# A change to a kernel

A Trainium2 kernel in raw Bass. Each change is traced through the code before it is run; then its result is given, and at the end why.

## The inputs

From the reference program:

~~~python
D_MODEL = 1024
BATCH = 1
SEQ = 1024
DEPTH = 1
N_MIXERS = 2
N_META = 16
CHUNK = 64
FRONT_PAD = CHUNK - N_META
MLSTM_HEADS = 4
MLSTM_DQK = 128
MLSTM_DV = 256
GLA_HEADS = 4
GLA_DK = 128
GLA_DV = 256
GLA_GATE_RANK = 16
GLA_TAU = 16.0
N_GROUPS = 4
EXPERTS_PER_GROUP = 8
N_EXPERTS = N_GROUPS * EXPERTS_PER_GROUP
TOP_K = 2
D_EXPERT = 512
MOE_BLOCK = 128
DEEPNORM_ALPHA = (2.0 * DEPTH) ** 0.25
DEEPNORM_BETA = (8.0 * DEPTH) ** -0.25
LN_EPS = 1e-5
NEG = -1e30
kernel_name = "hybrid_mlstm_gla_hier_moe_deepnorm"
~~~

The reference program's inputs, by name, type and shape:

~~~text
x: float32 [1, 1024, 1024]
meta_tokens: float32 [16, 1024]
l0_w_in: float32 [1024, 3080]
l0_b_gates: float32 [8]
l0_head_norm_w: float32 [1024]
l0_w_out: float32 [1024, 1024]
l0_ln1_g: float32 [1024]
l0_ln1_b: float32 [1024]
l0_w_group: float32 [1024, 4]
l0_b_group: float32 [4]
l0_w_router: float32 [1024, 32]
l0_b_router: float32 [32]
l0_w_gate: float32 [32, 1024, 512]
l0_w_up: float32 [32, 1024, 512]
l0_w_down: float32 [32, 512, 1024]
l0_ln2_g: float32 [1024]
l0_ln2_b: float32 [1024]
l1_w_in: float32 [1024, 3088]
l1_w_gate_up: float32 [16, 512]
l1_b_gate: float32 [512]
l1_head_norm_w: float32 [1024]
l1_w_out: float32 [1024, 1024]
l1_ln1_g: float32 [1024]
l1_ln1_b: float32 [1024]
l1_w_group: float32 [1024, 4]
l1_b_group: float32 [4]
l1_w_router: float32 [1024, 32]
l1_b_router: float32 [32]
l1_w_gate: float32 [32, 1024, 512]
l1_w_up: float32 [32, 1024, 512]
l1_w_down: float32 [32, 512, 1024]
l1_ln2_g: float32 [1024]
l1_ln2_b: float32 [1024]
~~~

## The kernel

This version passes the check below. Parts that the changes do not touch are left out, as marked.

~~~python
import concourse.bass as bass
from concourse import mybir
F32 = mybir.dt.float32
F32R = mybir.dt.float32r
BF16 = mybir.dt.bfloat16
I32 = mybir.dt.int32
U32 = mybir.dt.uint32
ALU = mybir.AluOpType
ACT = mybir.ActivationFunctionType
AX = mybir.AxisListType.X
P = 128
D = 1024
# ... lines 13 to 15 left out
NT = T // P
# ... lines 17 to 27 left out
NE = 32
# ... lines 29 to 32 left out
EXTRA = 16
ITEMS = NE + EXTRA
# ... lines 35 to 44 left out
NL = GPAD + NE
def wait(eng, sem, value):
    if isinstance(value, int) and value <= 0:
        return
    eng.wait_ge(sem, value)
def tile_cols(m):
    return slice(NMETA + m * P, NMETA + (m + 1) * P)
def halves(p):
    return slice(p * HALF, (p + 1) * HALF)
def build(nc, hcat, w_in, b_gates, head_norm_w, w_out, ln1_g, ln1_b, w_group, b_group, w_router,
# ... lines 55 to 63 left out
    cursor = [base]
    offsets = {}
    def at(name, shape, dt=F32):
        n = 1
        for s in shape[1:]:
            n *= s
        t = nc.alloc_sbuf_tensor_at(name, list(shape), dt, offset=cursor[0])
        offsets[name] = cursor[0]
        cursor[0] += (n * (2 if dt == BF16 else 4) + 31) // 32 * 32
        assert cursor[0] <= nc.sbuf_usable_end, (name, cursor[0])
        return t
# ... lines 75 to 106 left out
    lst = at("lst", [P, 2, 6])
    lmv = at("lmv", [P, 2, 4])
# ... lines 109 to 111 left out
    r_iota = at("r_iota", [P, P])
# ... lines 113 to 115 left out
    tokrow = at("tokrow", [P, ITEMS], I32)
    dstrow = at("dstrow", [P, ITEMS], I32)
    eidx = at("eidx", [1, ITEMS], I32)
    npm1 = at("npm1", [1, 4], I32)
# ... lines 120 to 126 left out
    slots = cursor[0]
    whi = [at(f"whi{s}", [P, PIECE], F32R) for s in range(2)]
    wlo = [at(f"wlo{s}", [P, PIECE], F32R) for s in range(2)]
    x_at = cursor[0]
    xhi = at("xhi", [P, KC, TA], F32R)
    xlo = at("xlo", [P, KC, TA], F32R)
    work = cursor[0]
# ... lines 134 to 136 left out
    xt_at = cursor[0]
    xt = [at(f"xt{i}", [P, D]) for i in range(2)]
    stage = [at(f"stage{i}", [P, 512]) for i in range(3)]
    gate_at = cursor[0]
# ... lines 141 to 144 left out
    cursor[0] = gate_at
    xtm = at("xtm", [NMETA, D])
    cursor[0] = xt_at
    cm_part = [at(f"cm_part{i}", [H, T], BF16) for i in range(3)]
    cursor[0] = offsets["gT"]
    wi = at("wi", [H, T])
    cursor[0] = offsets["aT"]
    wi_part = [at(f"wi_part{i}", [H, T], BF16) for i in range(2)]
    cursor[0] = xt_at + 3 * T * 2
    wi_part.append(at("wi_part2", [H, T], BF16))
    raw_out = [raw[1], nc.alloc_sbuf_tensor_at("raw_out1", [P, PIECE], F32, offset=offsets["wlo1"])]
    cursor[0] = offsets["raw0"]
# ... lines 157 to 163 left out
    assert cursor[0] <= offsets["stage0"]
    cursor[0] = offsets["stage0"]
    g1 = at("g1", [P, D])
# ... lines 167 to 169 left out
    qsT = at("qsT", [P, H, P])
    ks = at("ks", [P, H, P])
    r_kn = at("r_kn", [P, 4, NT, 2])
    r_eq = at("r_eq", [P, NT, 2, EXTRA], BF16)
    def over(t, name, shape, dt=F32):
        return nc.alloc_sbuf_tensor_at(name, list(shape), dt, offset=offsets[t])
    hres = [over(f"qkT{i}", f"hres{i}", [P, D]) for i in range(2)]
    z1 = [over(f"osig{i}", f"z1_{i}", [P, D]) for i in range(2)]
    h1t = [over(f"vext{i}", f"h1t{i}", [P, D]) for i in range(2)]
    h1T = over("cst", "h1T", [P, KC, P])
    cursor[0] = x_at
# ... lines 181 to 183 left out
    assert cursor[0] <= work
    cursor[0] = offsets["raw0"]
# ... lines 186 to 195 left out
    cursor[0] = offsets["cm_rows"]
# ... lines 197 to 200 left out
    r_oh = at("r_oh", [P, NT, 2, NE], BF16)
    r_a = at("r_a", [P, NT, NE], BF16)
    r_acum = at("r_acum", [P, NT + 1, NE], BF16)
    r_rank = at("r_rank", [P, NT, 2])
    r_pen = at("r_pen", [P, GROUPS])
    r_in = at("r_in", [P, NE])
    r_ex = at("r_ex", [P, 3, NE])
    assert cursor[0] <= offsets["hnw"]
    r_rhsx = [over("r_oh", f"r_rhsx{i}", [P, 2, NT, 2, EXTRA], BF16)[:, i] for i in range(2)]
    cursor[0] = offsets["qsT"]
    r_ohr = [at(f"r_ohr{i}", [P, 2, P], BF16) for i in range(2)]
    r_rhs = [at(f"r_rhs{i}", [P, 2, 2, NE], BF16) for i in range(2)]
    r_junk = at("r_junk", [P, 2, NE])
    r_t1 = at("r_t1", [P, NE])
    r_big = at("r_big", [P, NE])
# ... lines 216 to 232 stand in the diff
    g2, b2 = ln2_gb[:, 0, :], ln2_gb[:, 1, :]
    diags = nc.alloc_sbuf_tensor_at("diags", [P, 11, P], F32, offset=offsets["wlo0"] + 2 * D * 4)
    BY_PE = (1, 3, 4, 6, 7)
    SUM_BANK = {1: (0, 1), 3: (2, 3), 4: (4, 7), 6: (5, 6), 7: (0, 1)}
# ... lines 237 to 242 left out
    LIST_COLS = slice(0, NE)
    RANK_COLS = slice(64, 64 + NE)
    COUNT_COLS = slice(128, 128 + NE)
    CC_COLS = slice(384, 384 + NL)
    S = {}
# ... lines 248 to 266 left out
    scattered = [sem(f"scattered{s}") for s in range(2)]
    rows_landed = [sem(f"rows_landed{n}") for n in range(NT)]
    names = """wg_in small_in xm_landed ln1_in consts xT_mm x_hi x_lo wg_hi wg_lo wo_hi wo_lo grow_mm grow_cp
        gtok_mm g_cols g_logs b_mm aT_mm m_rows mb_mm g_arg gate_exp
# ... lines 271 to 277 stand in the diff
    N = {n: sem(n) for n in names}
    gate_w = w_gate.rearrange("e (p k) n -> e p (k n)", k=KC)
    up_w = w_up.rearrange("e (p k) n -> e p (k n)", k=KC)
    down_w = w_down.rearrange("e (p k) n -> e p (k n)", k=FC)
# ... lines 282 to 297 left out
    def _(sp):
        vec = lambda v, n: v.rearrange("(a n) -> a n", a=1).to_broadcast([n, v.shape[0]])
# ... lines 300 to 306 left out
        for part in range(4):
            c = slice(part * 1024, (part + 1) * 1024)
# ... lines 309 to 338 left out
        def load_residual(i):
            if i < 2:
                sp.wait_ge(N["qs_done"], 7 + i)
                sp.wait_ge(N["kx_mm"], 8)
# ... lines 343 to 351 stand in the diff
        sp.wait_ge(N["lo_done"], lo_count(4))
        load_qk(0)
        load_qk(1)
        sp.wait_ge(N["wi_in"], 48)
# ... lines 356 to 367 left out
        sp.dma_start(g1[:], vec(ln1_g, P)).then_inc(N["ln1_in"], 16)
# ... lines 369 to 371 left out
        for c in range(2, NT):
            load_qk(c)
            load_o(c)
            if c == 5:
                sp.wait_ge(N["cc_out"], 16)
                sp.dma_start(cgb[:].rearrange("p a n -> p (a n)"), cc_dram.rearrange("(o a) n -> o (a n)", o=1).to_broadcast([P, 2 * NL])).then_inc(N["cc_in"], 16)
# ... lines 378 to 380 left out
        load_residual(1)
        sp.wait_ge(N["wo_lo"], KC)
        load_expert(0, 0, 0)
        for i in range(2, NT):
# ... lines 385 to 400 stand in the diff
                load_expert(j, e, 1)
                load_expert(i * 2 + (2 + par), expert_of(i * 2 + (2 + par)), 0)
                load_expert(j, e, 2)
        j = pairs_m1 * 2 + 1
        e = expert_of(j)
        load_expert(j, e, 1)
        load_expert(j, e, 2)
        sp.wait_ge(N["g_mm"], pairs_m1 * 4 + 4)
# ... lines 409 to 413 left out
        for s in range(2):
            sp.wait_ge(scattered[s], pairs_m1 * 16 + 16)
# ... lines 416 to 425 left out
        for q in range(2):
            sp.wait_ge(N["f_out"], NT + q)
            c = slice(q * 512, (q + 1) * 512)
# ... lines 429 to 431 left out
    def _(pool):
# ... lines 433 to 452 left out
        g.iota(r_iota[:].bitcast(I32), [[1, P]], base=0, channel_multiplier=0)
# ... lines 454 to 457 left out
        g.tensor_copy(r_iota[:], r_iota[:].bitcast(I32))
# ... lines 459 to 480 left out
        last.then_inc(N["ones_ready"], 1)
        last_token, last_row = pool.to_reg(T - 1), pool.to_reg(2 * T - 1)
        def gather(j, b):
            if isinstance(j, int):
# ... lines 485 to 490 stand in the diff
                g.tensor_copy(rows, tokrow[:, bass.ds(j, 1)]).then_inc(tix_ready[b], 2)
                pool.wait_ge(N["xgT_mm"], (j - 1) * 2)
                pool.wait_ge(tix_ready[b], j - b + 2)
                pool.sem_inc(N["pool_passed"], 1)
            g.indirect_dma_start(xg[b][:], None, h1_dram[0:T, :], bass.IndirectOffsetOnAxis(rows.bitcast(U32), 0),
                                 bounds_check=last_token, oob_is_err=False).then_inc(gathered[b], 16)
        def scatter(j, b):
            jj = slice(j, j + 1) if isinstance(j, int) else bass.ds(j, 1)
            wait(pool, scattered[b], (j - b) * 8)
            g.tensor_copy(dix[b][:], dstrow[:, jj]).then_inc(dix_ready[b], 2)
            wait(pool, N["y_cp"], j * 2 + 2)
            wait(pool, dix_ready[b], j - b + 2)
# ... lines 503 to 520 stand in the diff
        for j in range(4):
            scatter(pairs_m2 * 2 + j, j % 2)
    @block.scalar
    def _(act):
        a = nc.scalar
# ... lines 526 to 532 left out
        def hi_first(part):
            act.wait_ge(first_landed[part], 16)
            c = slice(part * 1024, (part + 1) * 1024)
            a.activation(whi[0][:, c], raw[0][:, c], ACT.Copy).then_inc(N["hi_done"], 1)
        def wo_hi(q, ks_):
            act.wait_ge(out_landed[q], 16)
            act.wait_ge(N["v_mm"], len(VU) - 1 + q)
            for k in ks_:
                c = slice(k * 512, (k + 1) * 512)
                a.activation(whi[q][:, c], raw_out[q][:, c], ACT.Copy, scale=hnw[:, k:k + 1]).then_inc(N["wo_hi"], 1)
        def x_hi(n):
            for q in (2 * n, 2 * n + 1):
                half = q % 2
                act.wait_ge(N["xT_mm"], q + 1)
                a.activation(xhi[:, 4 * half:4 * half + 4, tile_cols(n)], ps[4 + q % 4][:].rearrange("p (k t) -> p k t", k=4), ACT.Copy).then_inc(N["x_hi"], 1)
# ... lines 548 to 630 left out
        def logit_constants():
            act.wait_ge(N["cc_mm"], 1)
            a.activation(ccs[:], ps[N_BANK[0]][0:2, CC_COLS], ACT.Copy).then_inc(N["cc_cp"], 1)
            for k in range(KC):
                last = a.activation(wgr[:, k, :], wgr[:, k, :], ACT.Copy, scale=gbc[:, k, 0:1])
            last.then_inc(N["wg_scaled"], 1)
            act.wait_ge(N["cc_cp"], 1)
            act.dma_start(cc_dram, ccs[:]).then_inc(N["cc_out"], 16)
# ... lines 639 to 663 left out
        def h1_store(i):
            act.wait_ge(N["h1_done"], i + 1)
            act.dma_start(h1_dram[i * P:(i + 1) * P, :], h1t[i % 2][:]).then_inc(h1_stored[i % 2], 16)
# ... lines 667 to 673 left out
        def hi_expert(j, k, p):
            wait(act, ex_landed[k][p], j * 16 + 16)
            if k == 0:
                wait(act, N["g_mm"], j * 2 + (p - 1))
            elif k == 1:
                wait(act, N["u2_mm"], j * 2 + (p - 1))
            else:
                wait(act, N["y2_mm"], j * 3 + (p - 1))
            a.activation(whi[k][:, halves(p)], raw_e[k][:, halves(p)], ACT.Copy).then_inc(e_hi[k], 1)
# ... lines 683 to 688 left out
        def silu(j):
            wait(act, N["g_mm"], j * 2 + 2)
# ... lines 691 to 702 left out
            z_T(i)
            h1_store(i)
        act.wait_ge(N["y_mm"], 2 * NT - 1)
        for p in range(2):
# ... lines 707 to 722 stand in the diff
                a.activation(hh[n], hh[n], ACT.Copy, scale=ALPHA).then_inc(N["f_scaled"], 1)
        def item(j, b, ahead=2):
            if ahead:
                hi_expert(j + 1, 1, 0)
                hi_expert(j + 1, 1, 1)
            if not ahead:
                scale_rows((0, 2))
            hidden_hi(j)
            if not ahead:
                act.wait_ge(N["w_arg"], 1)
                a.activation(r_g4[:], r_g4[:], ACT.Exp)
                a.activation(r_s[:, 1, :], r_s[:, 0, :], ACT.Exp).then_inc(N["w_exp"], 1)
            if ahead == 2:
                hi_expert(j + 2, 0, 0)
            if ahead:
                silu(j + 1)
            if ahead == 2:
                hi_expert(j + 2, 0, 1)
                xg_hi(j + 2, b)
            y_out(j, b, 0)
            if not ahead:
                scale_rows((5,))
            if ahead:
                hi_expert(j + 1, 2, 0)
            y_out(j, b, 1)
            if ahead:
# ... lines 749 to 754 stand in the diff
        item(pairs_m1 * 2, 0, ahead=1)
        item(pairs_m1 * 2 + 1, 1, ahead=0)
        def squares(n, done):
            act.wait_ge(N["f_mean"], done)
# ... lines 759 to 777 left out
    def _(dve):
        v = nc.vector
        tt, ts, stt = v.tensor_tensor, v.tensor_scalar, v.scalar_tensor_tensor
# ... lines 781 to 784 left out
        def newton_rsqrt(y, x, tmp):
            ts(y.bitcast(I32), x.bitcast(I32), -0.5, float(0x5F3759DF), ALU.mult, ALU.add)
            dve.drain()
            for _ in range(3):
                tt(tmp, y, y, ALU.mult)
                dve.drain()
                stt(tmp, tmp, -0.5, x, ALU.mult, ALU.mult)
                dve.drain()
                stt(y, tmp, 1.5, y, ALU.add, ALU.mult)
                dve.drain()
        def rsqrt_column(y, x, tmp):
# ... lines 796 to 800 left out
            for _ in range(3):
                stt(tmp, y, y, x, ALU.mult, ALU.mult)
                dve.drain()
                stt(y, tmp, 1.5, y, ALU.add, ALU.mult)
                dve.drain()
        def lo(g):
            for part in range(2):
                dve.wait_ge(N["hi_done"], lo_count(g - 1) + part + 1)
                c = halves(part)
                tt(wlo[g % 2][:, c], raw[g % 2][:, c], whi[g % 2][:, c].bitcast(F32), ALU.subtract).then_inc(N["lo_done"], 1)
        def lo_first(part):
            dve.wait_ge(N["hi_done"], part + 1)
            c = slice(part * 1024, (part + 1) * 1024)
            tt(wlo[0][:, c], raw[0][:, c], whi[0][:, c].bitcast(F32), ALU.subtract).then_inc(N["lo_done"], 1)
        def wo_lo(q, ks_):
            for k in ks_:
                dve.wait_ge(N["wo_hi"], KC * q + k + 1)
                c = slice(k * 512, (k + 1) * 512)
                stt(wlo[q][:, c], raw_out[q][:, c], hnw[:, k:k + 1], whi[q][:, c].bitcast(F32), ALU.mult, ALU.subtract).then_inc(N["wo_lo"], 1)
        def x_lo(n):
            for q in (2 * n, 2 * n + 1):
                half = q % 2
                dve.wait_ge(N["x_hi"], q + 1)
                cols = (slice(None), slice(4 * half, 4 * half + 4), tile_cols(n))
                tt(xlo[cols], ps[4 + q % 4][:].rearrange("p (k t) -> p k t", k=4), xhi[cols].bitcast(F32), ALU.subtract).then_inc(N["x_lo"], 1)
# ... lines 826 to 830 left out
        tt(wg16[:, :, 2 * H:], wg_raw[:], wg16[:, :, 0:2 * H].bitcast(F32), ALU.subtract).then_inc(N["wg_lo"], 1)
# ... lines 832 to 836 left out
        tt(xlo[:, :, 0:NMETA], ps[4][:, 0:KC * NMETA].rearrange("p (k t) -> p k t", k=KC), xhi[:, :, 0:NMETA].bitcast(F32), ALU.subtract).then_inc(N["x_lo"], 1)
# ... lines 838 to 847 left out
        tt(gts[:], rows16[:, :, 0:2 * H], bg[:].unsqueeze(1).to_broadcast([P, NG, 2 * H]), ALU.add)
# ... lines 849 to 851 left out
        stt(glf[:], gts[:, :, H:2 * H], -1.0, gts[:, :, H:2 * H], ALU.mult, ALU.max).then_inc(N["g_cols"], 1)
# ... lines 853 to 856 left out
        stt(glf[:], gts[:, :, H:2 * H], 0.0, gtmp[:], ALU.min, ALU.subtract).then_inc(N["g_cols"], 1)
# ... lines 858 to 861 left out
        tt(ga[:], gts[:, :, 0:H], gb[:], ALU.subtract).then_inc(N["g_cols"], 1)
# ... lines 863 to 879 left out
        tt(wi[:].rearrange("p (n t) -> p n t", t=P), mcar[:, 1:NG].unsqueeze(2).to_broadcast([H, NT, P]), cm[:, 1:, :], ALU.subtract).then_inc(N["wi_arg"], 1)
        ts(cm_part[0][:], cm_flat, -1.0, None, ALU.mult)
        dve.drain()
        stt(at_[:, 0:NT, :].rearrange("p n t -> p (n t)"), cm_flat, -1.0, cm_part[0][:], ALU.mult, ALU.subtract)
# ... lines 884 to 886 left out
        tt(cm_part[2][:], at_[:, 0:NT, :].rearrange("p n t -> p (n t)"), cm_part[1][:], ALU.subtract).then_inc(N["cm_split"], 1)
# ... lines 888 to 895 left out
        stt(garg[:, 0, 1:, :], gb[:, 1:, :], -1.0, gcm[:], ALU.mult, ALU.subtract)
        tt(garg[:, 1], ga[:], mlast, ALU.subtract)
        tt(warg[:], mprev, mlast, ALU.subtract).then_inc(N["g_arg"], 1)
# ... lines 899 to 901 left out
        tt(wi[:], wi[:], wi_part[0][:], ALU.subtract)
# ... lines 903 to 905 left out
        tt(wi_part[2][:], wi[:], wi_part[1][:], ALU.subtract).then_inc(N["wi_split"], 1)
# ... lines 907 to 909 left out
        tt(ks[0:NMETA], ps[F_BANK[0]][0:NMETA, :].rearrange("p (h d) -> p h d", h=H), gexp[0:NMETA, 1, 0, :].unsqueeze(2).to_broadcast([NMETA, H, DQ]), ALU.mult).then_inc(N["ksm_done"], 1)
# ... lines 911 to 918 left out
        def scale_k(c):
            dve.wait_ge(N["kx_mm"], c + 2)
            dve.wait_ge(N["u_mm"], 4 * c + 4)
            tt(ks[:], ps[F_BANK[0]][:].rearrange("p (h d) -> p h d", h=H), gexp[:, 1, 1 + c, :].unsqueeze(2).to_broadcast([P, H, DQ]), ALU.mult).then_inc(N["ks_done"], 1)
        def scale_q(c):
            dve.wait_ge(N["b_row_mm"], c + 1)
            wait(dve, N["n_mm"], 4 * c)
            tt(qsT[:].rearrange("p h t -> p (h t)"), ps[F_BANK[1]][:], qkT[c % 2][:, 0].rearrange("p h t -> p (h t)"), ALU.mult).then_inc(N["qs_done"], 1)
        def head_norm(c):
            dve.wait_ge(N["num_done"], 4 * c + 4)
            for h in range(H):
                v.bn_stats(bst[:, h, :], num[:, h, 0:DV])
            den = num[:, :, DV:DV + 1].rearrange("p h o -> p (h o)")
            stt(ep[:, 0, :], den, -1.0, den, ALU.mult, ALU.max)
            dve.drain()
            for h in range(H):
                v.bn_aggr(bmv[:, h, :], bst[:, h, :])
# ... lines 936 to 947 left out
            stt(ep[:, 7, :], mean, -1.0, ep[:, 5, :], ALU.mult, ALU.mult).then_inc(N["rs_done"], 1)
# ... lines 949 to 953 left out
        def gated_lo(c):
            for q in range(2):
                dve.wait_ge(N["o_hi"], 2 * c + q + 1)
                cols = (slice(None), slice(4 * q, 4 * q + 4), tile_cols(c))
                tt(xlo[cols], ps[U_BANK[q]][:].rearrange("p (k t) -> p k t", k=4), xhi[cols].bitcast(F32), ALU.subtract).then_inc(N["o_lo"], 1)
        def state(c):
            for h in range(H):
                dve.wait_ge(N["u_mm"], 4 * c + 5 + h)
                stt(cst[:, h, :], cst[:, h, :], wprev[:, 1 + c, h:h + 1], ps[U_BANK[h % 2]][:, 0:DV + 1], ALU.mult, ALU.add).then_inc(N["c_done"], 1)
                if c == NT - 2:
                    wo_lo(0, range(4 + h, 5 + h))
        def residual(i, q):
            s = slice(q * 512, (q + 1) * 512)
            if q == 0:
                dve.wait_ge(res_landed[i % 2], 16 * (i // 2 + 1))
                dve.wait_ge(N["ot_mm"], 2 * (NT - 1) + 2 * (i > 0))
# ... lines 970 to 992 stand in the diff
        def logit_terms():
            dve.wait_ge(N["cc_in"], 16)
            dve.wait_ge(N["ln1_in"], 16 * 8)
            dve.wait_ge(N["ones_ready"], 1)
            dve.wait_ge(N["n_mm"], 4 * NT)
            dve.wait_ge(N["consts"], 3)
            ts(cgb[:, 0, :], cgb[:, 0, :], -1.0, None, ALU.mult)
            tt(cgb[:, 1, :], cgb[:, 1, :], bgr[:], ALU.add)
# ... lines 1001 to 1007 stand in the diff
            dve.drain()
            stt(row, row, lmv[:, b, 2:3], cgb[:, 1, :], ALU.mult, ALU.add)
            dve.drain()
            v.max(r_gv[:, i, :], row[:, 0:GPAD])
            dve.drain()
            v.max_index(r_gi[:, i, :], r_gv[:, i, :], row[:, 0:GPAD])
            dve.drain()
            tt(r_pen[:], iota_g, r_gi[:, i, 0:1].to_broadcast([P, GROUPS]), ALU.not_equal)
            dve.drain()
            stt(r_in[:].rearrange("p (g e) -> p g e", g=GROUPS), r_pen[:].unsqueeze(2).to_broadcast([P, GROUPS, PER_GROUP]), NEG,
                row[:, GPAD:].rearrange("p (g e) -> p g e", g=GROUPS), ALU.mult, ALU.add)
            dve.drain()
            v.max(r_tv[:, i, :], r_in[:])
            dve.drain()
            v.max_index(r_ti[:, i, :], r_tv[:, i, :], r_in[:])
            dve.drain()
# ... lines 1024 to 1034 stand in the diff
            for k in range(2):
                stt(r_junk[:, k, :], r_oh[:, i, k, :], 1.0, ps[F_BANK[0]][:, RANK_COLS], ALU.mult, ALU.mult, accum_out=r_rank[:, i, k:k + 1])
            dve.drain()
            tt(r_ohr[i % 2][:], iota_s, r_rank[:, i, :].unsqueeze(2).to_broadcast([P, 2, P]), ALU.is_equal).then_inc(N["r_slot"], 1)
        def red(out, in_, op):
            v.tensor_reduce(out, in_, AX, op)
        def token_rows(bank, cols, at_col):
            n = cols.stop - cols.start
            stt(r_t1[:, 0:n], ps[bank][:, cols], 0.5, r_big[:, 0:n], ALU.is_lt, ALU.mult)
            dve.drain()
            stt(dstrow[:, at_col:at_col + n], ps[bank][:, cols], -1.0, r_t1[:, 0:n], ALU.add, ALU.add)
            dve.drain()
            return ts(tokrow[:, at_col:at_col + n], dstrow[:, at_col:at_col + n], 1, None, ALU.arith_shift_right)
        def item_count():
            dve.wait_ge(N["cnt_mm"], 1)
            v.tensor_copy(r_cnt[:], ps[U_BANK[1]][:, COUNT_COLS])
            dve.drain()
            tt(r_ex8[:], r_cnt[:].unsqueeze(2).to_broadcast([P, NE, 8]), r_thr[:].unsqueeze(1).to_broadcast([P, NE, 8]), ALU.is_gt)
            dve.drain()
            red(r_ex[:, 0, :], r_ex8[:], ALU.add)
            dve.drain()
# ... lines 1056 to 1061 stand in the diff
            dve.drain()
            red(r_e[:, 1, 0:EXTRA], r_cmp[:], ALU.add)
            v.tensor_copy(npm1[:, 1:2], r_e[:, 2, 0:1])
            dve.drain()
            ts(r_e[:, 0, NE:], r_e[:, 1, 0:EXTRA], float(NE - 1), None, ALU.min)
            ts(npm1[:, 0:1], npm1[:, 1:2], 1, None, ALU.arith_shift_right)
            dve.drain()
            v.tensor_copy(eidx[:], r_e[:, 0, :])
            ts(npm1[:, 2:3], npm1[:, 0:1], -1.0, None, ALU.add).then_inc(N["routed_n"], 1)
        def past_128():
            thr = r_thr[:].unsqueeze(1).to_broadcast([P, 2 * NT, 8])
            flat = lambda ap: ap.rearrange("p n k -> p (n k)")
            tt(r_c8[:].rearrange("p n k j -> p (n k) j"), flat(r_rank[:]).unsqueeze(2).to_broadcast([P, 2 * NT, 8]), thr, ALU.is_ge)
            tt(r_pr[:].rearrange("p n k e -> p (n k) e"), r_oh[:].rearrange("p n k e -> p (n k) e"), r_ex[:, 2, :].unsqueeze(1).to_broadcast([P, 2 * NT, NE]), ALU.mult)
            dve.drain()
            red(flat(r_kn[:, 0]), r_c8[:].rearrange("p n k j -> p (n k) j"), ALU.add)
            red(flat(r_kn[:, 1]), r_pr[:].rearrange("p n k e -> p (n k) e"), ALU.add)
        def past_128_items():
            flat = lambda ap: ap.rearrange("p n k -> p (n k)")
            rank, over_c, base, slot, item_x = flat(r_rank[:]), flat(r_kn[:, 0]), flat(r_kn[:, 1]), flat(r_kn[:, 2]), flat(r_kn[:, 3])
            dve.drain()
            stt(slot, over_c, -float(P), rank, ALU.mult, ALU.add)
            tt(base, base, over_c, ALU.add)
            dve.drain()
            stt(item_x, over_c, 1.0, base, ALU.min, ALU.mult)
            dve.drain()
            tt(r_eq[:].rearrange("p n k j -> p (n k) j"), r_iota[:, 1:EXTRA + 1].unsqueeze(1).to_broadcast([P, 2 * NT, EXTRA]),
               item_x.unsqueeze(2).to_broadcast([P, 2 * NT, EXTRA]), ALU.is_equal)
# ... lines 1090 to 1098 stand in the diff
            dve.drain()
            token_rows(U_BANK[1], slice(0, EXTRA), NE).then_inc(N["routed_x"], 1)
        def expert_weights():
            tt(r_g4[:], lg[:, :, 0:GROUPS], r_gv[:, :, 0:1].to_broadcast([P, NT, GROUPS]), ALU.subtract)
            tt(r_s[:, 0, :], r_tv[:, :, 1], r_tv[:, :, 0], ALU.subtract).then_inc(N["w_arg"], 1)
# ... lines 1104 to 1112 left out
        def weight_diagonals(j):
            dve.drain()
            dve.wait_ge(N["g_mm"], j * 2 + 2)
# ... lines 1116 to 1140 left out
        residual(0, 0)
        residual(0, 1)
        gate_rows(NT - 1)
        norm_sums(0)
        gated_lo(NT - 1)
        residual(1, 0)
        residual(1, 1)
        norm_rows(0)
        logit_terms()
        norm_sums(1)
        norm_rows(1)
        top_two(0)
        residual(2, 0)
        residual(2, 1)
        slots(0)
        norm_sums(2)
        top_two(1)
        slots(1)
        norm_rows(2)
        residual(3, 0)
        residual(3, 1)
        top_two(2)
# ... lines 1163 to 1180 stand in the diff
            for q in range(2):
                wait(dve, N["xg_hi"], j * 2 + (q + 1))
                s = slice(4 * q, 4 * q + 4)
                tt(xglo[b][:, s, :].rearrange("p k t -> p (k t)"), ps[q][:], xghi[b][:, s, :].rearrange("p k t -> p (k t)").bitcast(F32), ALU.subtract).then_inc(N["xg_lo"], 1)
        def times_up(j):
            wait(dve, N["silu_done"], j + 1)
            wait(dve, N["u2_mm"], j * 2 + 2)
            tt(gu[:], sg[:], ps[3][:], ALU.mult).then_inc(N["gu_done"], 1)
# ... lines 1189 to 1206 stand in the diff
                lo_expert(j + 1, 1, 0)
            hidden_lo(j)
# ... lines 1209 to 1215 stand in the diff
            if ahead == 2:
                lo_expert(j + 2, 0, 0)
                lo_expert(j + 2, 0, 1)
                xg_lo(j + 2, b)
# ... lines 1220 to 1230 stand in the diff
        item(pairs_m1 * 2 + 1, 1, ahead=0)
        def expert_sum(n):
            dve.wait_ge(N["f_scaled"], (0, 2, 5).index(n) + 1)
            dve.wait_ge(rows_landed[n], 32)
            stt(hh[n], yy[n][:, 0, :], wts[:, n, 0:1], hh[n], ALU.mult, ALU.add)
# ... lines 1236 to 1238 left out
            stt(hh[n], yy[n][:, 1, :], wts[:, n, 1:2], hh[n], ALU.mult, ALU.add, accum_out=fsum[:, n, 0:1])
# ... lines 1240 to 1244 left out
        def centred(n):
            dve.drain()
            stt(yy[n][:, 1, :], hh[n], fneg[:, n:n + 1], g2, ALU.add, ALU.mult)
        def spread(m):
            cols = slice(m, m + 4)
# ... lines 1250 to 1253 left out
        def final(n, c=slice(0, D)):
            stt(yy[n][:, 0, c], yy[n][:, 1, c], frs[:, n:n + 1], b2[:, c], ALU.mult, ALU.add).then_inc(N["f_out"], 1)
# ... lines 1256 to 1280 left out
        for q in range(2):
            final(NT - 1, slice(q * 512, (q + 1) * 512))
    @block.tensor
    def _(pe):
# ... lines 1285 to 1291 left out
        def x_T(n):
            pe.wait_ge(xt_landed[n % 2], 16 * (n // 2 + 1))
            xv = xt[n % 2][:].rearrange("p (m k) -> p k m", k=KC)
            for half in range(2):
                q = 2 * n + half
                wait(pe, N["x_lo"], q - 3)
                for k in range(4):
                    last = t.transpose(ps[4 + q % 4][:, k * P:(k + 1) * P], xv[:, 4 * half + k, :], ident[:])
# ... lines 1300 to 1316 left out
        def qk_unit(u):
            kind, grp, h = unit(u)
            wait(pe, N["unit_cp"], u - 2)
            slot = 0 if kind == "q" else 1
            c0, c1 = (NMETA + 512 * grp, NMETA + 512 * grp + 512) if kind == "q" else K_SPLIT[grp]
            wh, wl, hc = chunked(whi[slot]), chunked(wlo[slot]), slice(h * DQ, (h + 1) * DQ)
# ... lines 1323 to 1360 left out
        def logit_constants():
# ... lines 1362 to 1366 left out
            last.then_inc(N["cc_mm"], 1)
# ... lines 1368 to 1395 left out
        def values(i, ks_=range(KC)):
            m, q = VU[i]
            c = slice(0, NMETA) if m == NT else tile_cols(m)
# ... lines 1399 to 1450 left out
        def attend(c):
            pe.wait_ge(N["qs_done"], c + 1)
            pe.wait_ge(N["v_cp"], VU.index((c, 1)) + 1)
            if c == 2:
                pe.wait_ge(N["cc_cp"], 1)
# ... lines 1456 to 1458 left out
            for h in range(H):
# ... lines 1460 to 1462 left out
                t.matmul(ps[N_BANK[h % 2]][:, 0:DV + 1], qsT[:, h, :], cst[:, h, :], start=False, stop=True).then_inc(N["n_mm"], 1)
# ... lines 1464 to 1491 left out
        def z_T(i):
# ... lines 1493 to 1495 left out
            zv = z1[i % 2][:].rearrange("p (m k) -> p k m", k=KC)
# ... lines 1497 to 1500 left out
        def logits(i):
            pe.wait_ge(N["ht_cp"], 2 * i + 2)
            pe.wait_ge(N["wg_scaled"], 1)
            wait(pe, N["r_slot"], i)
# ... lines 1505 to 1507 left out
        def ranks(i):
            pe.wait_ge(N["r_hot"], i + 1)
# ... lines 1510 to 1512 left out
            t.matmul(out_i, onesb[:], r_acum[:, i, :], start=False, stop=True).then_inc(N["rk_mm"], 1)
        def token_list(i):
            pe.wait_ge(N["r_slot"], i + 1)
            for k in range(2):
                for part in range(2):
                    last = t.matmul(ps[F_BANK[1]][:, LIST_COLS], r_ohr[i % 2][:, k, :], r_rhs[i % 2][:, part, k, :],
# ... lines 1519 to 1525 stand in the diff
                    for k in range(2):
                        last = t.matmul(ps[U_BANK[1]][:, 0:EXTRA], r_ohrx[:, n, k, :], r_rhsx[part][:, n, k, :],
                                        start=part == 0 and n == 0 and k == 0, stop=part == 1 and n == NT - 1 and k == 1)
            last.then_inc(N["rx_mm"], 1)
# ... lines 1530 to 1532 left out
        for c in range(NT):
# ... lines 1534 to 1540 left out
            half = [values, out_half][c == NT - 1]
            args = [(5 + 2 * c,), (0, 1)][c == NT - 1]
            half(*args, range(0, 4))
# ... lines 1544 to 1547 left out
            half(*args, range(4, KC))
# ... lines 1549 to 1585 left out
            out_half(i, 1, range(0, 4))
            ranks(i - 1)
            out_half(i, 1, range(4, KC))
        token_list(NT - 2)
        z_T(NT - 1)
# ... lines 1591 to 1596 stand in the diff
            wait(pe, N["xg_lo"], j * 2)
            xv = xg[b][:].rearrange("p (m k) -> p k m", k=KC)
            for q in range(2):
                for k in range(4):
                    last = t.transpose(ps[q][:, k * P:(k + 1) * P], xv[:, 4 * q + k, :], ident[:])
                last.then_inc(N["xgT_mm"], 1)
        def up_or_gate(j, b, k, bank, done, chunks=range(KC)):
            wh = whi[k][:].rearrange("p (k n) -> p k n", k=KC)
            wl = wlo[k][:].rearrange("p (k n) -> p k n", k=KC)
            for kk in chunks:
                if kk % 4 == 0:
                    wait(pe, e_lo[k], j * 2 + (kk // 4 + 1))
# ... lines 1609 to 1614 stand in the diff
            up_or_gate(j, b, 0, 2, N["g_mm"], range(0, 3))
        def gate_end(j, b):
            up_or_gate(j, b, 0, 2, N["g_mm"], range(3, KC))
        def up(j, b):
            wait(pe, N["gu_done"], j)
            up_or_gate(j, b, 1, 3, N["u2_mm"])
# ... lines 1621 to 1627 left out
        def down(j):
# ... lines 1629 to 1632 left out
            for q in range(2):
                c = slice(q * 512, (q + 1) * 512)
# ... lines 1635 to 1637 left out
                    last = mm3(ps[5 + q][:], ghi[:, k, :], glo[:, k, :], wh[:, k, c], wl[:, k, c], k == 0, k == FC - 1)
                    if k == FC - 1 or (q == 1 and k == 1):
                        last.then_inc(N["y2_mm"], 1)
        def item(j, b, ahead=2):
            up(j, b)
# ... lines 1643 to 1666 stand in the diff
        item(pairs_m1 * 2 + 1, 1, ahead=0)
        def residual_in(n):
            pe.wait_ge(rows_landed[n], 16)
            for q in range(2):
# ... lines 1671 to 1680 left out
        pe.wait_ge(scattered[1], pairs_m1 * 16 + 16)
        residual_in(4)
        pe.wait_ge(N["y_cp"], pairs_m1 * 4 + 4)
# ... lines 1684 to 1712 left out
~~~

## The check

Each version is built for the chip and then run in the instruction-level simulator with its race detector on. The run must end, and the outputs must be finite and agree with the reference within bounds. A version can fail by a data race, a semaphore race, a deadlock, NaN or inf, wrong values, a read of memory that it has not written, or a refusal by the build. The simulator fills memory that was never written with NaN and refuses most reads of bytes that still belong to an earlier tile.

## Change 1, to the kernel above

~~~diff
--- before.py
+++ after.py
@@ -216,17 +216,17 @@
     r_g4 = at("r_g4", [P, NT, GROUPS])
     r_s = at("r_s", [P, 4, NT])
     cursor[0] = offsets["qsT"]
+    r_cmp = at("r_cmp", [1, EXTRA, NE])
+    r_cnt = at("r_cnt", [P, NE])
+    r_ex8 = at("r_ex8", [P, NE, 8])
+    r_e = at("r_e", [1, 3, ITEMS])
+    assert cursor[0] <= offsets["r_kn"]
+    cursor[0] = offsets["qsT"]
     r_ohrx = at("r_ohrx", [P, NT, 2, P], BF16)
     cursor[0] = offsets["qsT"]
     r_pr = at("r_pr", [P, NT, 2, NE], BF16)
     r_c8 = at("r_c8", [P, NT, 2, 8])
     assert cursor[0] <= offsets["r_kn"]
-    cursor[0] = offsets["yt1"]
-    r_cnt = at("r_cnt", [P, NE])
-    r_ex8 = at("r_ex8", [P, NE, 8])
-    r_e = at("r_e", [1, 3, ITEMS])
-    r_cmp = at("r_cmp", [1, EXTRA, NE])
-    assert cursor[0] <= offsets["tix0"]
     hh = [over(("raw1", "whi0")[n // 4], f"hh{n}", [P, 4, D])[:, n % 4, :] for n in range(NT)]
     yy = [over(("raw_up", "raw_down", "whi1", "wlo1")[n // 2], f"yy{n}", [P, 2, 2, D])[:, n % 2] for n in range(NT)]
     ln2_gb = over("wlo0", "ln2_gb", [P, 2, D])
@@ -271,7 +271,7 @@
         wi_arg wi_exp cm_split wi_split cm_in wi_in hi_done lo_done unit_mm unit_cp
         v_mm v_cp ones_ready kx_mm ks_done ksm_done e_mm ew_done s_mm sw_done b_row_mm qs_done n_mm num_done
         u_mm c_done rs_done nn_done gated_done ot_mm o_hi o_lo y_mm z_done h1_done ht_mm ht_cp lg_mm lg_done
-        cc_mm cc_cp cc_out cc_in wg_scaled r_hot rk_mm r_slot list_mm cnt_mm routed routed_n
+        cc_mm cc_cp cc_out cc_in wg_scaled r_hot rk_mm r_slot list_mm counted cnt_mm routed routed_n
         rx_done rx_mm routed_x w_arg w_exp pool_passed
         xgT_mm xg_hi xg_lo g_mm silu_done u2_mm gu_done guT_mm g_hi g_lo y2_mm y_cp
         ln2_in f_scaled diag_in second_landed f_mm f_sum f_mean f_sq f_out out_stored""".split()
@@ -343,9 +343,9 @@
             else:
                 sp.wait_ge(N["z_done"], 2 * (i - 1))
             sp.dma_start(hres[i % 2][:], hcat[tile_cols(i), :]).then_inc(res_landed[i % 2], 16)
-        def load_expert(j, e, k):
+        def load_expert(j, e, k, parts=range(2)):
             src = (gate_w, up_w, down_w)[k]
-            for p in range(2):
+            for p in parts:
                 wait(sp, e_lo[k], j * 2 + (p - 1))
                 half = src[e, :, halves(p)] if isinstance(e, int) else src[bass.ds(e, 1), :, halves(p)].rearrange("e p n -> p (e n)")
                 sp.dma_start(raw_e[k][:, halves(p)], half).then_inc(ex_landed[k][p], 16)
@@ -385,16 +385,21 @@
             load_residual(i)
         sp.wait_ge(N["y_mm"], 2 * NT)
         load_expert(0, 0, 1)
+        load_expert(0, 0, 2, [0])
         for s in range(2):
             sp.wait_ge(h1_stored[s], 16 * (NT // 2))
-        load_expert(0, 0, 2)
         sp.wait_ge(gathered[0], 16)
+        load_expert(0, 0, 2, [1])
         load_expert(1, 1, 0)
+        for j in range(1, 5):
+            load_expert(j, j, 1)
+            load_expert(j, j, 2)
+            load_expert(j + 1, j + 1, 0)
         sp.wait_ge(N["routed_n"], 1)
         pairs_m1 = sp.value_load(npm1[0:1, 0:1], min_val=NE // 2 - 1, max_val=ITEMS // 2 - 1)
         def expert_of(j):
             return sp.value_load(eidx[0:1, bass.ds(j, 1)], min_val=0, max_val=NE - 1)
-        with sp.Fori(0, pairs_m1) as i:
+        with sp.Fori(2, pairs_m1) as i:
             for par in range(2):
                 j = i * 2 + (1 + par)
                 e = expert_of(j)
@@ -485,6 +490,8 @@
                 rows = tokrow[:, j:j + 1]
                 pool.sem_inc(tix_ready[b], 2)
                 wait(pool, N["xgT_mm"], (j - 1) * 2 if j > 1 else 0)
+                if j == 0:
+                    pool.wait_ge(N["routed"], 1)
             else:
                 rows = tix[b][:]
                 pool.wait_ge(gathered[b], (j - b) * 8)
@@ -503,18 +510,17 @@
             pool.sem_inc(N["pool_passed"], 1)
             g.indirect_dma_start(ys[0:2 * T, :], bass.IndirectOffsetOnAxis(dix[b][:].bitcast(U32), 0), yt[b][:], None,
                                  bounds_check=last_row, oob_is_err=False).then_inc(scattered[b], 16)
-        pool.wait_ge(N["routed"], 1)
         for s in range(2):
             pool.wait_ge(h1_stored[s], 16 * (NT // 2))
         for j in range(4):
             gather(j, j % 2)
-        for j in range(6):
+        for j in range(8):
             scatter(j, j % 2)
             gather(4 + j, j % 2)
         pool.wait_ge(N["routed_n"], 1)
         pool.wait_ge(N["routed_x"], 1)
         pairs_m2 = pool.value_load(npm1[0:1, 2:3], min_val=NE // 2 - 2, max_val=ITEMS // 2 - 2)
-        with pool.Fori(3, pairs_m2) as i:
+        with pool.Fori(4, pairs_m2) as i:
             for b in range(2):
                 scatter(i * 2 + b, b)
                 gather(i * 2 + (4 + b), b)
@@ -707,16 +713,15 @@
             hi_expert(0, 0, p)
         z_T(NT - 1)
         h1_store(NT - 1)
-        for k in (1, 2):
-            for p in range(2):
-                hi_expert(0, k, p)
+        for p in range(2):
+            hi_expert(0, 1, p)
+        hi_expert(0, 2, 0)
         xg_hi(0, 0)
+        hi_expert(0, 2, 1)
         hi_expert(1, 0, 0)
         xg_hi(1, 1)
         hi_expert(1, 0, 1)
         silu(0)
-        act.wait_ge(N["routed_n"], 1)
-        pairs_m1 = act.value_load(npm1[0:1, 0:1], min_val=NE // 2 - 1, max_val=ITEMS // 2 - 1)
         def scale_rows(tiles):
             for n in tiles:
                 act.wait_ge(rows_landed[n], 16)
@@ -749,6 +754,8 @@
                 hi_expert(j + 1, 2, 1)
         item(0, 0)
         item(1, 1)
+        act.wait_ge(N["routed_n"], 1)
+        pairs_m1 = act.value_load(npm1[0:1, 0:1], min_val=NE // 2 - 1, max_val=ITEMS // 2 - 1)
         with act.Fori(1, pairs_m1) as i:
             item(i * 2, 0)
             item(i * 2 + 1, 1)
@@ -970,23 +977,34 @@
                 wait(dve, N["ht_mm"], 2 * (i - 1))
             dve.wait_ge(N["y_mm"], 2 * i + q + 1)
             stt(z1[i % 2][:, s], hres[i % 2][:, s], ALPHA, ps[Z_BANK[(2 * i + q) % 4]][:], ALU.mult, ALU.add).then_inc(N["z_done"], 1)
-        def norm_sums(i):
-            dve.drain()
-            z, b = z1[i % 2], i % 2
-            for q in range(2):
-                v.bn_stats(lst[:, q, :], z[:, q * 512:(q + 1) * 512])
-            dve.drain()
-            v.bn_aggr(lmv[:, b, 0:2], lst[:].rearrange("p a b -> p (a b)"))
-            dve.drain()
+        def half_sums(i, q):
+            dve.drain()
+            v.bn_stats(lst[:, q, :], z1[i % 2][:, q * 512:(q + 1) * 512])
+        def row_sums(i):
+            dve.drain()
+            v.bn_aggr(lmv[:, i % 2, 0:2], lst[:].rearrange("p a b -> p (a b)"))
+            dve.drain()
+        def centre(i):
+            b = i % 2
             if i == 0:
                 dve.wait_ge(N["ln1_in"], 16 * 8)
                 dve.wait_ge(N["n_mm"], 4 * NT)
             wait(dve, h1_stored[b], 16 * (i // 2))
-            stt(h1t[b][:], z[:], lmv[:, b, 0:1], g1[:], ALU.subtract, ALU.mult)
-        def norm_rows(i):
+            stt(h1t[b][:], z1[b][:], lmv[:, b, 0:1], g1[:], ALU.subtract, ALU.mult)
+        def norm_sums(i):
+            half_sums(i, 0)
+            half_sums(i, 1)
+            row_sums(i)
+            centre(i)
+        def inverse(i):
             b = i % 2
             rsqrt_column(lmv[:, b, 2:3], lmv[:, b, 1:2], lmv[:, b, 3:4])
+        def shift(i):
+            b = i % 2
             stt(h1t[b][:], h1t[b][:], lmv[:, b, 2:3], b1[:], ALU.mult, ALU.add).then_inc(N["h1_done"], 1)
+        def norm_rows(i):
+            inverse(i)
+            shift(i)
         iota_g = r_iota[:, 0:GROUPS]
         iota_e = r_iota[:, 0:NE].unsqueeze(1).to_broadcast([P, 2, NE])
         iota_s = r_iota[:].unsqueeze(1).to_broadcast([P, 2, P])
@@ -1001,7 +1019,7 @@
             v.memset(r_acum[:, 0, :], 0.0)
             v.memset(r_big[:], 1e6)
             dve.drain()
-        def top_two(i):
+        def choice(i):
             b, row = i % 2, lg[:, i, :]
             dve.wait_ge(N["lg_mm"], i + 1)
             stt(row, cgb[:, 0, :], lmv[:, b, 0:1], ps[F_BANK[0]][:, 0:NL], ALU.mult, ALU.add).then_inc(N["lg_done"], 1)
@@ -1024,11 +1042,18 @@
             tt(r_oh[:, i], iota_e, r_ti[:, i, 0:2].unsqueeze(2).to_broadcast([P, 2, NE]), ALU.is_equal)
             dve.drain()
             tt(r_a[:, i, :], r_oh[:, i, 0, :], r_oh[:, i, 1, :], ALU.add).then_inc(N["r_hot"], 1)
+        def marks(i):
+            b = i % 2
             wait(dve, N["list_mm"], i - 1)
             tt(r_rhs[b][:, 0], r_oh[:, i], r_val0[:].unsqueeze(2).to_broadcast([P, 2, NE]), ALU.mult)
             ts(r_rhs[b][:, 1], r_oh[:, i], float(2 * P * i), None, ALU.mult)
+        def so_far(i):
             dve.drain()
             tt(r_acum[:, i + 1, :], r_acum[:, i, :], r_a[:, i, :], ALU.add)
+        def top_two(i):
+            choice(i)
+            marks(i)
+            so_far(i)
         def slots(i):
             dve.wait_ge(N["rk_mm"], i + 1)
             dve.drain()
@@ -1056,6 +1081,7 @@
             v.tensor_tensor_scan(r_ex[:, 1, :], r_ex[:, 0, :], r_ex[:, 0, :], 0.0, ALU.add, ALU.max)
             dve.drain()
             tt(r_ex[:, 2, :], r_ex[:, 1, :], r_ex[:, 0, :], ALU.subtract)
+        def item_list():
             tt(r_cmp[:], r_iota[0:1, 0:EXTRA].unsqueeze(2).to_broadcast([1, EXTRA, NE]), r_ex[0:1, 1, :].unsqueeze(1).to_broadcast([1, EXTRA, NE]), ALU.is_ge)
             v.tensor_copy(r_e[:, 0, 0:NE], r_iota[0:1, 0:NE])
             ts(r_e[:, 2, 0:1], r_ex[0:1, 1, NE - 1:NE], float(NE - 1), None, ALU.add)
@@ -1090,9 +1116,10 @@
             dve.drain()
             tt(r_rhsx[0], r_eq[:], r_val0[:].unsqueeze(1).unsqueeze(3).to_broadcast([P, NT, 2, EXTRA]), ALU.mult)
             tt(r_rhsx[1], r_eq[:], r_val1[:].unsqueeze(2).unsqueeze(3).to_broadcast([P, NT, 2, EXTRA]), ALU.mult)
-        def past_128_slots():
+        def past_128_slots(half):
             slot = r_kn[:, 2].rearrange("p n k -> p (n k)")
-            tt(r_ohrx[:].rearrange("p n k s -> p (n k) s"), r_iota[:].unsqueeze(1).to_broadcast([P, 2 * NT, P]), slot.unsqueeze(2).to_broadcast([P, 2 * NT, P]), ALU.is_equal).then_inc(N["rx_done"], 1)
+            m = slice(half * NT, half * NT + NT)
+            tt(r_ohrx[:].rearrange("p n k s -> p (n k) s")[:, m, :], r_iota[:].unsqueeze(1).to_broadcast([P, NT, P]), slot[:, m].unsqueeze(2).to_broadcast([P, NT, P]), ALU.is_equal).then_inc(N["rx_done"], 1)
         def rows_past_128():
             dve.wait_ge(N["rx_mm"], 1)
             v.memset(r_big[:], 1e6)
@@ -1163,18 +1190,32 @@
         norm_sums(3)
         slots(2)
         norm_rows(3)
-        for i in range(4, NT):
+        for i in range(4, NT - 1):
             residual(i, 0)
             top_two(i - 1)
             slots(i - 1)
             residual(i, 1)
             norm_sums(i)
             norm_rows(i)
-        top_two(NT - 1)
+        residual(NT - 1, 0)
+        top_two(NT - 2)
+        half_sums(NT - 1, 0)
+        slots(NT - 2)
+        residual(NT - 1, 1)
+        half_sums(NT - 1, 1)
+        row_sums(NT - 1)
+        inverse(NT - 1)
+        centre(NT - 1)
+        choice(NT - 1)
+        shift(NT - 1)
+        marks(NT - 1)
         def lo_expert(j, k, p):
             wait(dve, e_hi[k], j * 2 + (p + 1))
             tt(wlo[k][:, halves(p)], raw_e[k][:, halves(p)], whi[k][:, halves(p)].bitcast(F32), ALU.subtract).then_inc(e_lo[k], 1)
         slots(NT - 1)
+        so_far(NT - 1)
+        dve.drain()
+        dve.sem_inc(N["counted"], 1)
         dve.wait_ge(N["list_mm"], NT)
         token_rows(F_BANK[1], LIST_COLS, 0).then_inc(N["routed"], 1)
         def xg_lo(j, b):
@@ -1189,18 +1230,16 @@
         def hidden_lo(j):
             wait(dve, N["g_hi"], j + 1)
             tt(glo[:].rearrange("p k t -> p (k t)"), ps[4][:], ghi[:].rearrange("p k t -> p (k t)").bitcast(F32), ALU.subtract).then_inc(N["g_lo"], 1)
-        for k in range(2):
-            for p in range(2):
-                lo_expert(0, k, p)
+        for p in range(2):
+            lo_expert(0, 0, p)
+        lo_expert(0, 1, 0)
         xg_lo(0, 0)
+        lo_expert(0, 1, 1)
         for p in range(2):
             lo_expert(0, 2, p)
-        item_count()
         lo_expert(1, 0, 0)
         xg_lo(1, 1)
         lo_expert(1, 0, 1)
-        dve.wait_ge(N["routed_n"], 1)
-        pairs_m1 = dve.value_load(npm1[0:1, 0:1], min_val=NE // 2 - 1, max_val=ITEMS // 2 - 1)
         def item(j, b, ahead=2):
             times_up(j)
             if ahead:
@@ -1209,7 +1248,7 @@
             if not ahead:
                 expert_weights()
                 weight_diagonals(j)
-            if isinstance(j, int) and j == 3:
+            if isinstance(j, int) and j == 7:
                 rows_past_128()
             if ahead:
                 lo_expert(j + 1, 1, 1)
@@ -1220,11 +1259,22 @@
             if ahead:
                 lo_expert(j + 1, 2, 0)
                 lo_expert(j + 1, 2, 1)
-            if isinstance(j, int) and j < 3:
-                (past_128, past_128_items, past_128_slots)[j]()
-        for j in range(4):
+            if isinstance(j, int):
+                if j == 0:
+                    item_count()
+                if j == 1:
+                    item_list()
+                if j == 2:
+                    past_128()
+                if j == 3:
+                    past_128_items()
+                if j in (4, 5):
+                    past_128_slots(j - 4)
+        for j in range(8):
             item(j, j % 2)
-        with dve.Fori(2, pairs_m1) as i:
+        dve.wait_ge(N["routed_n"], 1)
+        pairs_m1 = dve.value_load(npm1[0:1, 0:1], min_val=NE // 2 - 1, max_val=ITEMS // 2 - 1)
+        with dve.Fori(4, pairs_m1) as i:
             item(i * 2, 0)
             item(i * 2 + 1, 1)
         item(pairs_m1 * 2, 0, ahead=1)
@@ -1519,7 +1569,7 @@
                                     start=i == 0 and k == 0 and part == 0, stop=i == NT - 1 and k == 1 and part == 1)
             last.then_inc(N["list_mm"], 1)
         def list_past_128():
-            pe.wait_ge(N["rx_done"], 1)
+            pe.wait_ge(N["rx_done"], 2)
             pe.wait_ge(N["ht_cp"], 2 * NT)
             for part in range(2):
                 for n in range(NT):
@@ -1591,6 +1641,7 @@
         logits(NT - 1)
         ranks(NT - 1)
         token_list(NT - 1)
+        pe.wait_ge(N["counted"], 1)
         t.matmul(ps[U_BANK[1]][:, COUNT_COLS], onesb[:], r_acum[:, NT, :], start=True, stop=True).then_inc(N["cnt_mm"], 1)
         def rows_T(j, b):
             wait(pe, gathered[b], (j - b) * 8 + 16)
@@ -1609,6 +1660,10 @@
                 last = mm3(ps[bank][:], xghi[b][:, kk, :], xglo[b][:, kk, :], wh[:, kk, :], wl[:, kk, :], kk == 0, kk == KC - 1)
                 if kk % 4 == 3:
                     last.then_inc(done, 1)
+        def first_gate():
+            for q in range(2):
+                pe.wait_ge(N["xg_lo"], q + 1)
+                up_or_gate(0, 0, 0, 2, N["g_mm"], range(4 * q, 4 * q + 4))
         def gate_begin(j, b):
             wait(pe, N["xg_lo"], j * 2 + 2)
             wait(pe, N["silu_done"], j)
@@ -1643,24 +1698,22 @@
             if ahead:
                 gate_begin(j + 1, 1 - b)
             hidden_T(j)
-            if isinstance(j, int) and j == 3:
+            if isinstance(j, int) and j == 6:
                 list_past_128()
             if ahead:
                 gate_end(j + 1, 1 - b)
             if ahead == 2:
                 rows_T(j + 2, b)
             down(j)
-        pe.wait_ge(N["routed"], 1)
         pe.wait_ge(N["lg_done"], NT)
         rows_T(0, 0)
-        gate_begin(0, 0)
-        gate_end(0, 0)
+        first_gate()
         rows_T(1, 1)
+        for j in range(8):
+            item(j, j % 2)
         pe.wait_ge(N["routed_n"], 1)
         pairs_m1 = pe.value_load(npm1[0:1, 0:1], min_val=NE // 2 - 1, max_val=ITEMS // 2 - 1)
-        for j in range(4):
-            item(j, j % 2)
-        with pe.Fori(2, pairs_m1) as i:
+        with pe.Fori(4, pairs_m1) as i:
             item(i * 2, 0)
             item(i * 2 + 1, 1)
         item(pairs_m1 * 2, 0, ahead=1)
~~~

### Trace

Step 1. Hunks in order.
- `r_cmp, r_cnt, r_ex8, r_e` move from `yt1` to `qsT`.
- Semaphore `counted` is added.
- `load_expert` takes `parts`.
- SP loads half 0 of (0,2) early and half 1 after `gathered[0]`, loads experts for j=1..4 with fixed indices, and its loop starts at 2.
- Pool waits for `routed` inside `gather(0)`, runs eight fixed scatters, and its loop starts at 4.
- ACT reorders its first casts and waits for `routed_n` after item 1.
- DVE splits the norm and `top_two`, reorders tile 7, adds `item_list`, cuts `past_128_slots` in two, and runs eight fixed items.
- PE waits for `counted`, uses `first_gate`, drops its `routed` wait, moves `list_past_128` to j=6, waits for `rx_done` 2 and runs eight fixed items.

Step 2. The new overlay, in bytes from `qsT`. `r_cmp` is 16*32*4=2048, `r_cnt` 128 (to 2176), `r_ex8` 1024 (to 3200), `r_e` 576 (to 3776). `qsT` and `ks` take 4096 before `r_kn`, so the assert holds. Beneath lie `r_ohr` 0-1024, `r_rhs` to 1536, `r_junk` to 1792, `r_t1` to 1920, `r_big` to 2048, `r_g4` to 2176 and `r_s` to 2304. Could PE still read `r_ohr` or `r_rhs`? `dve.wait_ge(N["list_mm"], NT)` precedes every item, so no. `r_big` and `r_t1` are last read by the first `token_rows`, and `rows_past_128` fills `r_big` again. `r_g4` and `r_s` are first written in the last item.

Step 3. Later users of those bytes. `past_128` (j=2) writes `r_pr` 0-1024 and `r_c8` 1024-1536 after `item_list` (j=1) has reduced `r_cmp` and copied `r_e`. `past_128_slots(0)` and `(1)` write 2048 bytes each of `r_ohrx`, at j=4 and j=5. `r_big` at j=7 lies inside `r_ohrx`, but `dve.wait_ge(N["rx_mm"], 1)` stands first, and that increment is on the last matmul reading it.

Step 4. DVE read after write. The skill's VectorE page says the pipeline flush does not make this safe. `item_list` reads `r_ex` row 1, whose scan is followed by a drain in `item_count`. Row 2 has no drain directly behind it, but `item_list` drains before `past_128` reads it. `r_kn[:, 2]` is drained inside `past_128_items`.

Step 5. Tile 7. After `residual(7,0)`, `top_two(6)` uses `lmv[:,0]`, while tile 7 uses `lmv[:,1]`. `half_sums` drains before each `bn_stats`, and `row_sums` drains on both sides. `inverse` ends in a drain. `centre(7)` waits `h1_stored[1]`>=48. `choice(7)` separates it from `shift(7)` by many drains. Can `choice(7)` hang by preceding `h1_done` 8? It needs `lg_mm` 8, hence `ht_cp` 16. ACT reaches `z_T(NT - 1)` before `h1_store(NT - 1)`, and its earlier store needs only `h1_done` 7. PE `logits(7)` needs `r_slot` 7, given by `slots(6)`. There is no cycle through the printed lines; `z_T`'s own PE waits are left out.

Step 6. Counts. `ranks(7)` reads `r_acum[:,7]`, made by `so_far(6)`. `r_acum[:,8]` now comes after `slots(7)`; it is drained, `counted` is incremented, and PE waits for it before the count matmul. `marks(7)` waits `list_mm` 6 and precedes `r_slot` 8.

Step 7. Dropped `routed` wait on PE. Do `rows_T(0,0)` writes hit banks 0 and 1 while DVE reads the list? `rows_T` waits `gathered[0]` 16, and that DMA is issued after `pool.wait_ge(N["routed"], 1)`. The order survives transitively.

Step 8. `item_count` now reads `ps[U_BANK[1]][:, COUNT_COLS]` after item 0 has begun on PE, which no longer waits for `routed_n`. Items write banks 0,1 (`rows_T`), 2 (gate), 3 (up) and 5,6 (down); bank 4 holds the hidden transpose. `U_BANK` is in lines left out. The passing `list_past_128` wrote this bank in the middle of item 3: between the two gate halves (not 2), just after the hidden transpose into 4 (not 4), and unordered with `rows_T(5)` before the DVE read (not 0,1). Bank 3 is not excluded this way, since `up(4)` follows `down(3)`, which needs `g_lo` after the old read. Bank 7 is the bank no item names. If it were 3, `up(0)` would destroy the counts; the printed lines leave that open, with 7 the natural fit.

Step 9. The extra list. `rx_done` reaches 2 at DVE items 4 and 5; PE waits at item 6, before `down(6)`; DVE waits `rx_mm` in item 7. PE at 6 needs only DVE work up to item 6. The count columns were read at j=0, and the bank-wide bit clear leaves data in place. `r_rhsx` overwrites `r_oh` at j=3, and its last reader is `past_128` at j=2.

Step 10. `first_gate`. q=0 waits `xg_lo` 1 and runs chunks 0-3 (`g_mm` 1); q=1 waits 2 and runs 4-7 (`g_mm` 2). `start` comes only at kk==0. ACT's `hi_expert(1,0,0)` waits `g_mm` 1 and half 1 waits 2, matching the chunks read. `lo_expert(0,0,*)` precedes `xg_lo(0,0)`, so the weights are there.

Step 11. SP. For (5,0) it waits `e_lo[0]` 9 and 10, meeting `lo_expert(4,0,*)` in item 2. (4,2) waits 7 and 8 from `lo_expert(3,2,*)`, also item 2. (2,2) waits 3 and 4, the end of item 0, whose inputs (1,1), (1,2), (2,0) were issued earlier. The loop at i=2 starts with j=5. Experts 0..31 equal item numbers because `r_e[:, 0, 0:NE]` copies the iota. Early half 0 of (0,2) sits after `y_mm` 2*NT; where `raw_down` lies is left out. Half 1 waits for `gathered[0]`, and nothing before that gather needs it.

Step 12. Pool. Fixed scatters are 0..7 and gathers 0..11; the loop starts at scatter 8, gather 12. For j=12 `tix_ready[0]` needs 14: six earlier times 2, plus this one. Gather 11 waits `xgT_mm` 20, from `rows_T(9)` in PE item 7. `tokrow` columns 32 up are written at DVE item 7, while Pool reads only 0..11 until `routed_x`. The minimum `pairs_m2` is 14, above 4.

Step 13. `routed_n` comes in DVE item 1. ACT waits after issuing its own item 1, DVE after item 7, PE after item 7, each before its first load of `npm1`. Nothing in DVE items 0 and 1 needs ACT item 2.

Step 14. No fault is established. The riskiest access is `item_count`'s read of `U_BANK[1]` beside running items; the write side is closed by `dve.wait_ge(N["cnt_mm"], 1)`, and its safety from overwriting rests on the bank being outside 0..6. Next is the overlay at `qsT`, closed by the `list_mm` wait. The forecast is a pass, with the hidden bank table the main doubt.

Verdict before the run: it passes the check (chance of passing: 80 in 100).

### Result

The version passed the check. It also gave the right result on a Trainium2 chip.

## Why change 1 passed

A near version failed with a data race:

~~~text
RaceCondition: Single-core race (core 0)
WRITE(r_cmp_200) without proper synchronization with prior op READ(yt1_167) that updates scattered1 to 16, but this WRITE only waited on scattered1 >= 0. The prior op is SDMA packets on SWDGE queue 0 (qPoolDynamic) engines 0,1,2,3,4,5,6,7,8,9,10,11,12,13,14,15 (#42 on engine 0).
Prior Instruction I-819 :  PL DMACopy out=[dt.float32@expert_rows_set:[[1024, 2048], [1, 1024]]] in=[dt.float32@yt1_167_set:[[1024, 128], [1, 1024]], dt.uint32@dix1_171_set:[[1, 128], [1, 1]], R[Pool_val_2047_792]] queue=qPoolDynamic mode=Copy oob_is_err=False cce_op=AluOpType.bypass single_packet=False ant_dge_precooked=False  update:S[scattered1]+=16
[cut]
~~~

From that version to this one:

~~~diff
--- before.py
+++ after.py
@@ -217,4 +217,10 @@
     r_s = at("r_s", [P, 4, NT])
     cursor[0] = offsets["qsT"]
+    r_cmp = at("r_cmp", [1, EXTRA, NE])
+    r_cnt = at("r_cnt", [P, NE])
+    r_ex8 = at("r_ex8", [P, NE, 8])
+    r_e = at("r_e", [1, 3, ITEMS])
+    assert cursor[0] <= offsets["r_kn"]
+    cursor[0] = offsets["qsT"]
     r_ohrx = at("r_ohrx", [P, NT, 2, P], BF16)
     cursor[0] = offsets["qsT"]
@@ -222,10 +228,4 @@
     r_c8 = at("r_c8", [P, NT, 2, 8])
     assert cursor[0] <= offsets["r_kn"]
-    cursor[0] = offsets["yt1"]
-    r_cnt = at("r_cnt", [P, NE])
-    r_ex8 = at("r_ex8", [P, NE, 8])
-    r_e = at("r_e", [1, 3, ITEMS])
-    r_cmp = at("r_cmp", [1, EXTRA, NE])
-    assert cursor[0] <= offsets["tix0"]
     hh = [over(("raw1", "whi0")[n // 4], f"hh{n}", [P, 4, D])[:, n % 4, :] for n in range(NT)]
     yy = [over(("raw_up", "raw_down", "whi1", "wlo1")[n // 2], f"yy{n}", [P, 2, 2, D])[:, n % 2] for n in range(NT)]
~~~

The place most likely to break is the scratch of `item_count` and `item_list`. Before change 1, `item_count()` ran whole before item 0, and DVE then waited for `routed_n`. At that point no item had filled `yt1`, so its bytes were free. Change 1 moves `item_count` to the end of DVE item 0 and `item_list`, which writes `r_cmp`, to the end of item 1. By then ACT's item 1 fills `yt[1]`, and Pool's scatter 1 may be reading it. DVE has no wait on `scattered[1]` there.

The near version kept `cursor[0] = offsets["yt1"]`. Its message names exactly that pair: the write of `r_cmp_200` against the DMA's read of `yt1_167`, which takes `scattered1` to 16, while the write had waited only for 0.

This version places the four tensors at `offsets["qsT"]`. They take 2048+128+1024+576 = 3776 bytes of the 4096 before `r_kn`. PE's reads of `r_ohr` and `r_rhs` there end before `dve.wait_ge(N["list_mm"], NT)`. After that wait the other printed users of those bytes up to item 3 are DVE's own, in queue order with drains; PE reads `r_ohrx` only after `rx_done`. The deciding rule, that a compute engine may overwrite a buffer whose last reader is a DMA only after that DMA's completion is known, comes from the message and agrees with the skill's DMA page.

The trace in hindsight. Step 2 decided it, with step 3: they recount the new overlay and close it with the `list_mm` wait. One sentence of step 8 is false: the `g_lo` that `down(3)` needs comes from `hidden_lo(3)`, which stands before the old `rows_past_128()` in the DVE item, so it does not order `up(4)` after the old read. By step 8's own argument bank 3, and 5 and 6, which `down(3)` writes, are therefore excluded too, and the doubt it left at bank 3 was not needed. The other steps hold. What is missing is the reason for the move: step 1 notes that the scratch leaves `yt1`, but no step asks whether `yt1` would be busy in items 0 and 1, the hazard the near run shows. Step 14 ranks the overlay only second. Step 8 rested on the left-out `U_BANK` and on elimination. Step 5 left `z_T`'s PE waits open, and step 11 the place of `raw_down`. The passing simulator run settles these doubts for the checker; the correct chip run gives no sign of harm from them.

To carry over. When a computation that uses a borrowed buffer is moved later, into the item pipeline, check whether that buffer's owner is live there, down to the scatter DMA that reads it, and then who last read the buffer it is moved to.
